# A change to a kernel

A Trainium2 kernel in Tile. Each change is traced through the code before it is run; then its result is given, and at the end why.

## The inputs

From the reference program:

~~~python
D_MODEL = 1024
BATCH = 1
SEQ = 1024
DEPTH = 2
N_MIXERS = 2
N_HY_LAYERS = (DEPTH + 1) // 2
N_AT_LAYERS = DEPTH // 2
HEAD_DIM = 64
D_MIX = D_MODEL
MEM_LEN = 256
MEM_HEADS = 4
D_MEM = MEM_HEADS * HEAD_DIM
D_MAIN = D_MIX - D_MEM
N_Q_HEADS = D_MAIN // HEAD_DIM
N_KV_HEADS = 4
GQA_GROUP = N_Q_HEADS // N_KV_HEADS
Q_BLOCK = 128
GRID_W = 64
ROPE_THETA = 10000.0
ROPE_AXIS_DIM = HEAD_DIM // 2
HY_ORDER = 2
HY_SHORT = 3
HY_BANDS = 16
HY_EMB = 1 + 2 * HY_BANDS
HY_FILT = 64
HY_DECAY_TARGET = 1e-2
HY_FAST_PCT = 0.3
HY_SLOW_PCT = 1.5
N_EXPERTS = 16
EC_CAPACITY_FACTOR = 2
EXPERT_FF = 768
NORM_EPS = 1e-6
D_IN_HY = 3 * D_MAIN + D_MEM
D_IN_AT = D_MAIN + 2 * N_KV_HEADS * HEAD_DIM + D_MEM
N_EVEN = (DEPTH + 1) // 2
N_ODD = DEPTH // 2
DN_ALPHA = (2.0 * DEPTH) ** 0.25
DN_BETA = (8.0 * DEPTH) ** -0.25
RNN_WIDTH = D_MODEL // 2
RNN_HEADS = 8
RNN_HEAD_DIM = RNN_WIDTH // RNN_HEADS
CONV_WIDTH = 4
RG_C = 8.0
MLA_HEADS = 8
MLA_NOPE = 64
MLA_ROPE = 32
MLA_V = 64
def setup_inputs(seed=0):
    out = dict(first_inputs(seed))
    for name, value in second_inputs(seed + 1).items():
        if name != "x":
            out[name + "_2"] = value
    return out
def setup_inputs(seed=0):
    import zlib
    import numpy as np
    out = dict(_drawn_inputs(seed))
    spreads = {}
    factors = {'ffn_norm_g': 2.925,
     'mem_norm_g': 8.0,
     'hy_filt_b1': 8.0,
     'hy_filt_b2': 8.0,
     'hy_filt_freq': 8.0,
     'at_q_norm_g': 8.0,
     'at_k_norm_g': 8.0,
     'ab_conv_b_2': 3.322,
     'ab_gate_a_b_2': 28.665,
     'ab_gate_x_b_2': 8.0,
     'mla_q_norm_2': 8.0,
     'mla_kv_norm_2': 8.0,
     'mla_w_uq_2': 2.734,
     'ssd_conv_b_2': 5.395,
     'ssd_norm_2': 2.978,
     'ssd_ln_b_2': 2.761}
    for name, (base, spread) in spreads.items():
        noise = np.random.default_rng([zlib.crc32(name.encode()), seed]).standard_normal(out[name].shape)
        drawn = base * np.exp(spread * noise) if base else spread * noise
        out[name] = __import__('jax').numpy.asarray(drawn.astype(out[name].dtype))
    for name, factor in factors.items():
        out[name] = (out[name] * factor).astype(out[name].dtype)
    return out
~~~

## The kernel

This version passes the check below. Parts that the changes do not touch are left out, as marked.

~~~python
from contextlib import ExitStack, contextmanager
import math
import numpy as np
import concourse.bass as bass
import concourse.bacc as bacc
import concourse.tile as tile
from concourse import mybir
F32 = mybir.dt.float32
F32R = mybir.dt.float32r
BF16 = mybir.dt.bfloat16
I32 = mybir.dt.int32
AF = mybir.ActivationFunctionType
OP = mybir.AluOpType
# ... lines 14 to 16 left out
P = 128
T = 1024
D = 1024
NT = T // P
KT = D // P
# ... lines 22 to 24 left out
def shape_constants():
# ... lines 26 to 58 left out
    cs, sn = np.cos(ang).astype(f), np.sin(ang).astype(f)
# ... lines 60 to 65 left out
class Kern:
    def __init__(self, ctx, tc, a):
# ... lines 68 to 70 left out
        self.dram = ctx.enter_context(tc.tile_pool(name="dram", bufs=1, space=DRAM))
        self.small = ctx.enter_context(tc.tile_pool(name="small", bufs=4))
# ... lines 73 to 75 left out
    def psum(self, name="acc", tag=None):
        tag = tag or name
        n, bufs = self.spec[tag]
        return self.ps.tile([P, 512 * n], F32, name=name, tag=tag, bufs=bufs)
    def pool(self, name, bufs, side=None):
# ... lines 81 to 83 left out
    def staged(self, side=None, n=2048, bufs=2):
        with self.pool("stage", bufs, side=side) as self.stage:
            self.stage_n = n
            yield
    def raw(self, k, n):
        return self.stage.tile([P, self.stage_n], F32, name="raw", tag="raw")[:, 0:k * n].rearrange("p (k n) -> p k n", k=k)
# ... lines 90 to 103 left out
    def split(self, hi, lo, src, hi_eng="act", lo_eng="dve"):
        nc = self.nc
        if hi_eng == "act":
            nc.scalar.activation(out=hi, in_=src, func=AF.Copy)
        else:
            nc.vector.tensor_copy(out=hi, in_=src)
        e = nc.vector if lo_eng == "dve" else nc.gpsimd
        e.tensor_tensor(out=lo, in0=src, in1=hi.bitcast(F32), op=OP.subtract)
    def rsqrt(self, v, n):
        V = self.nc.vector
# ... lines 114 to 116 left out
        V.tensor_scalar(out=y.bitcast(I32), in0=v.bitcast(I32), scalar1=1, scalar2=None, op0=OP.arith_shift_right)
        V.tensor_scalar(out=m, in0=v, scalar1=-0.5, scalar2=None, op0=OP.mult)
        V.tensor_scalar(out=y.bitcast(I32), in0=y.bitcast(I32), scalar1=-1.0, scalar2=float(0x5F3759DF), op0=OP.mult, op1=OP.add)
# ... lines 120 to 134 left out
        raw = self.small.tile([P, P], F32, name=name + "_r", tag="colraw", bufs=2)
# ... lines 136 to 144 left out
    def mm(self, out, lhsT, rhs, start, stop):
        self.nc.tensor.matmul(out=out, lhsT=lhsT, rhs=rhs, start=start, stop=stop)
    def norm_stats(self, src, junk, ss):
        self.nc.scalar.activation(out=junk, in_=src, func=AF.Square, accum_out=ss)
    def to_T(self, xn, hi, lo, t, tags=("tp", "tp")):
# ... lines 150 to 155 left out
    def mm3(self, ps, wh, wl, uh, ul, kt, n=1024, first=True, last=True):
        hs = [(o, min(512, n - o)) for o in range(0, n, 512)]
# ... lines 158 to 162 left out
def load_w(K, pool, W, c0, n, kt, name, lo_eng="dve", tag=None):
    kw = lambda x: dict(name=name + x, tag=tag + x) if tag else dict(name=name + x)
    hi = pool.tile([P, kt, n], F32R, **kw("h"))
    lo = pool.tile([P, kt, n], F32R, **kw("l"))
# ... lines 167 to 169 left out
        raw = K.raw(m, n)
        K.nc.sync.dma_start(out=raw, in_=wv[:, k:k + m])
        K.split(hi[:, k:k + m], lo[:, k:k + m], raw, lo_eng=lo_eng)
    return hi, lo
def weight_blocks(K, pool, W, c0, n, lo_eng="dve", bufs=2, tag=""):
# ... lines 175 to 181 left out
        hi = pool.tile([P, KT, P], F32R, name="wh", tag="wh" + tag, bufs=bufs)
        lo = pool.tile([P, KT, P], F32R, name="wl", tag="wl" + tag, bufs=bufs)
# ... lines 184 to 201 left out
        self.K = K
# ... lines 203 to 211 left out
class Hyena:
    def __init__(self, K):
        self.K, self.nc, self.a = K, K.nc, K.a
# ... lines 215 to 219 left out
        K, a = self.K, self.a
# ... lines 221 to 224 left out
        K, nc = self.K, self.nc
        hi = pool.tile([P, n], F32R, name=f"{name}{c0}h")
        lo = pool.tile([P, n], F32R, name=f"{name}{c0}l")
# ... lines 228 to 245 left out
        V, G = nc.vector, nc.gpsimd
# ... lines 247 to 265 left out
        V.tensor_tensor(out=d2, in0=rc[:, 512:256:-1], in1=rc[:, 0:256], op=OP.subtract)
        V.tensor_tensor(out=s2[:, 1:256], in0=dq[:, 255:0:-1], in1=dq[:, 257:512], op=OP.add)
# ... lines 268 to 273 left out
        K = self.K
# ... lines 275 to 288 left out
        K, mh, ml = self.K, self.mh, self.ml
# ... lines 290 to 321 left out
        K, nc, a = self.K, self.nc, self.a
        V = nc.vector
# ... lines 324 to 335 left out
        V.tensor_copy(out=vc, in_=pv[0:64, 0:3])
# ... lines 337 to 345 left out
        V.tensor_tensor(out=h2s[64:128], in0=s, in1=h2s[0:64].bitcast(F32), op=OP.subtract)
    def stream_block(self, cb, wh, wl, uh, ul, wk):
        K, nc = self.K, self.nc
# ... lines 349 to 357 left out
        K, nc, a = self.K, self.nc, self.a
# ... lines 359 to 370 left out
    def filter_in(self, g, o, h2s, wk, zp):
        K, nc, a = self.K, self.nc, self.a
        V = nc.vector
        w3 = a["hy_filt_w3"][0].rearrange("f (o d c) -> f o d c", o=2, d=2)[:, o, :, g * 256:(g + 1) * 256]
        raw = self.dp[o].tile([P, 2, 256], F32, name="w3r", tag="w3r")
        for q in range(2):
            nc.sync.dma_start(out=raw[q * 64:(q + 1) * 64], in_=w3)
        wh = self.dp[o].tile([P, 2, 256], F32R, name="w3h", tag="w3h")
        wl = self.dp[o].tile([P, 2, 256], F32R, name="w3l", tag="w3l")
# ... lines 380 to 383 left out
                d = self.dp[g % 2].tile([P, T], F32, name="dec", tag="dec", bufs=2)
# ... lines 385 to 387 left out
        for ci in range(2):
# ... lines 389 to 392 left out
            for d in range(2):
                ps = K.psum("filt")
                cs = slice(ci * P, (ci + 1) * P)
# ... lines 396 to 434 left out
        K = self.K
# ... lines 436 to 454 left out
        K, nc = self.K, self.nc
        V = nc.vector
# ... lines 457 to 483 left out
    def conv_out(self, g, o, z, Y, gate, wk, mixT):
        K, nc, mh, ml, ih, il = self.K, self.nc, self.mh, self.ml, self.ih, self.il
        V = nc.vector
        for ci in range(2):
            cs = slice(ci * P, (ci + 1) * P)
# ... lines 489 to 519 left out
            H = wk.tile([P, 513], F32, name="H", tag="H", bufs=1)
# ... lines 521 to 540 left out
def hyena_mixer(K, src, mixT, mems):
    a = K.a
    hy = Hyena(K)
    with K.pool("hyc", 1, side="right") as hc:
        h2s = hc.tile([P, T], F32R, name="h2s")
        hy.kw0 = hc.tile([P, 1], F32, name="kw0")
        K.nc.sync.dma_start(out=hy.kw0, in_=a["kw0"][:, :])
        with ExitStack() as st:
            st.enter_context(K.staged("right"))
            ent = lambda n, b: st.enter_context(K.pool(n, b, side="right"))
            wp, cvp, up = ent("w0", 2), ent("cv0", 2), ent("u0", 1)
# ... lines 552 to 555 left out
            W = a["hy_w_in"][0]
# ... lines 557 to 583 left out
def first_norm(K, pool, src, g, hi, lo, dst=None, each=None, bufs=8, gp=None, x0=None):
    nc, V = K.nc, K.nc.vector
# ... lines 586 to 603 left out
        V.tensor_scalar(out=ss, in0=ss, scalar1=1.0 / D, scalar2=EPS, op0=OP.mult, op1=OP.add)
# ... lines 605 to 614 left out
    V = K.nc.vector
    k = pool.tile([P, n], F32, name="ex_k", tag="ex_k")
    p = pool.tile([P, n], F32, name="ex_p", tag="ex_p")
    V.tensor_scalar(out=x, in0=x, scalar1=-87.0, scalar2=None, op0=OP.max)
    V.tensor_scalar(out=k, in0=x, scalar1=1.4426950408889634, scalar2=12582912.0, op0=OP.mult, op1=OP.add)
    V.tensor_scalar(out=k, in0=k, scalar1=12582912.0, scalar2=None, op0=OP.subtract)
    V.scalar_tensor_tensor(out=x, in0=k, scalar=-0.693359375, in1=x, op0=OP.mult, op1=OP.add)
    V.scalar_tensor_tensor(out=x, in0=k, scalar=2.12194440054690583e-4, in1=x, op0=OP.mult, op1=OP.add)
    V.tensor_scalar(out=p, in0=x, scalar1=1.0 / 5040, scalar2=1.0 / 720, op0=OP.mult, op1=OP.add)
    V.tensor_tensor(out=p, in0=p, in1=x, op=OP.mult)
    for c in (1.0 / 120, 1.0 / 24, 1.0 / 6, 0.5, 1.0):
        V.scalar_tensor_tensor(out=p, in0=p, scalar=c, in1=x, op0=OP.add, op1=OP.mult)
    V.tensor_scalar(out=k.bitcast(I32), in0=k, scalar1=127.0, scalar2=8388608.0, op0=OP.add, op1=OP.mult)
    V.scalar_tensor_tensor(out=x, in0=p, scalar=1.0, in1=k, op0=OP.add, op1=OP.mult)
class Mem:
    def __init__(self, K, layer):
        self.K, self.layer = K, layer
# ... lines 632 to 635 left out
        K = self.K
        raw = K.raw(4, 256)
        K.nc.sync.dma_start(out=raw, in_=self.d.rearrange("b p n -> p b n"))
# ... lines 639 to 645 left out
    def kv(self, pool, mt, wp, mem):
        K, a = self.K, self.K.a
        M = 256
        hi, lo = mem
        W = a["w_mem_kv"][self.layer]
# ... lines 651 to 654 left out
        for cb, (wh, wl) in enumerate(weight_blocks(K, wp, W, 0, 2, lo_eng="pool")):
# ... lines 656 to 661 left out
        wh, wl = load_w(K, mt, W, M, M, KT, "v", tag="v", lo_eng="pool")
# ... lines 663 to 686 left out
        K = self.K
# ... lines 688 to 696 left out
    def attend(self, wk, mixT, row0, pair, qs, tg, pk=None):
        K = self.K
# ... lines 699 to 750 left out
def pT(K, prob, ph, pl, tt, pool=None, off=()):
# ... lines 752 to 765 left out
def out_heads(K, pool, ph, pl, kv, dst, tag="tp", sums=None):
# ... lines 767 to 788 left out
class Moe:
    def __init__(self, K, layer):
        self.K, self.layer = K, layer
# ... lines 792 to 794 left out
        K, nc, a = self.K, self.K.nc, self.K.a
# ... lines 796 to 817 left out
        K = self.K
# ... lines 819 to 825 left out
    def mix_out(self, mixT, W, xsrc):
        K, nc, a = self.K, self.K.nc, self.K.a
# ... lines 828 to 830 left out
        with ExitStack() as st:
# ... lines 832 to 844 left out
            for t in range(NT):
                ts = slice(t * P, (t + 1) * P)
# ... lines 847 to 862 left out
    def route_tile(self, wk, h, t, project):
        K, nc = self.K, self.K.nc
        V = nc.vector
        ts = slice(t * P, (t + 1) * P)
# ... lines 867 to 875 left out
        for i, (c0, c1) in enumerate(zip(cuts, cuts[1:])):
            cs = slice(c0, c1)
# ... lines 878 to 890 left out
        V.tensor_scalar(out=ss, in0=ss, scalar1=1.0 / D, scalar2=EPS, op0=OP.mult, op1=OP.add)
# ... lines 892 to 896 left out
        V.tensor_reduce(out=lg, in_=ps[:, P:2 * P].rearrange("p (j e) -> p e j", j=4)[:, 0:NE], axis=AX.X, op=OP.add)
        mx = self.sp.tile([P, 1], F32, name="rmx", tag="rmx", bufs=2)
        V.tensor_reduce(out=mx, in_=lg, axis=AX.X, op=OP.max)
        V.tensor_scalar(out=self.e[:, t % 2], in0=lg, scalar1=mx, scalar2=rs, op0=OP.subtract, op1=OP.mult)
# ... lines 901 to 909 left out
    def affinities(self, t):
        K, V = self.K, self.K.nc.vector
# ... lines 912 to 914 left out
        V.tensor_reduce(out=sm, in_=e, axis=AX.X, op=OP.add)
        V.reciprocal(out=sm, in_=sm)
        sb = sm.rearrange("p (t o) -> p t o", o=1).broadcast_to([P, 2, NE])
        for j in range(2):
            hs = slice(j * 64, (j + 1) * 64)
            V.tensor_tensor(out=self.affp[hs, t // 2, j, :, 0:NE], in0=e[hs], in1=sb[hs], op=OP.mult)
        V.tensor_tensor(out=self.aff[:, t:t + 2], in0=e, in1=sb, op=OP.mult)
    def fall(self, src, s):
        V = self.K.nc.vector
# ... lines 924 to 934 left out
        V = self.K.nc.vector
        oth = self.sp.tile([n, CAP], F32, name="half", tag=f"half{n}", bufs=2)
        V.tensor_copy(out=oth, in_=top[n:2 * n])
        bit = self.sp.tile([n, CAP], F32, name="bitonic", tag=f"bitonic{n}", bufs=4)
        V.tensor_tensor(out=bit, in0=top[0:n], in1=oth[:, ::-1], op=OP.max)
# ... lines 940 to 942 left out
        self.K.nc.vector.tensor_tensor(out=bit, in0=a, in1=b[:, ::-1], op=OP.max)
# ... lines 944 to 1004 left out
    def raw(self, n, c, other=False):
        return (self.rawp2 if other else self.rawp).tile([P, 3072], F32, name="mwr", tag="mwr")[:, 0:n * c].rearrange("p (k c) -> p k c", k=n)
# ... lines 1007 to 1019 left out
    def accumulate(self, ps, parts, xh, xl, W, c):
# ... lines 1021 to 1023 left out
        for k0 in range(0, kt, n):
            wh, wl = self.load(W, k0, n, c)
# ... lines 1026 to 1122 left out
class Gqa:
    def __init__(self, K):
        self.K = K
    def tables(self, pool, tmp):
# ... lines 1127 to 1129 left out
        cs, sn = raw[:, 0].rearrange("p (t d) -> p t d", d=64), raw[:, 1].rearrange("p (t d) -> p t d", d=64)
# ... lines 1131 to 1133 left out
        self.st = pool.tile([P, NT, 2, 64], F32, name="rst")
# ... lines 1135 to 1142 left out
    def rotated(self, wk, ps, u, t):
# ... lines 1144 to 1146 left out
        A = 1 if u else 2
        H = 8 // A
# ... lines 1149 to 1172 left out
    def project(self, u, ws, wk, uh, ul, t):
        K, nc = self.K, self.K.nc
        ts = slice(t * P, (t + 1) * P)
# ... lines 1176 to 1279 left out
def layer_norm_out(K, wk, x, gb, bb, dst):
    nc, V = K.nc, K.nc.vector
    st = K.small.tile([P, 2, 6], F32, name="bst", tag="bst")
# ... lines 1283 to 1293 left out
class Ab:
# ... lines 1295 to 1303 left out
    def block(self, w, uh, ul, name):
        K = self.K
        wh, wl = w
# ... lines 1307 to 1309 left out
    def gate_weights(self, pool):
        K, nc, a = self.K, self.K.nc, self.K.a
        self.gw = {}
        for nm in ("a", "x"):
# ... lines 1314 to 1320 left out
            K.split(hi, lo, raw)
            self.gw[nm] = (hi, lo)
    def rnn(self, wk, wp, yT, uh, ul):
        K, nc, a = self.K, self.K.nc, self.K.a
        W = a["ab_w_in_2"][0]
        x_w, g_w = weight_blocks(K, wp, W, 0, 4, bufs=1, tag="x"), weight_blocks(K, wp, W, 512, 8, tag="g")
        for cb in range(4):
            h = self.recurrence(wk, cb, self.block(next(x_w), uh, ul, "xr"))
# ... lines 1329 to 1332 left out
            yT.store(cb, h)
        for cb in range(4):
# ... lines 1335 to 1337 left out
            yT.store(4 + cb, q)
    def recurrence(self, wk, cb, ps):
# ... lines 1340 to 1342 left out
        conv4(K, xr, ps, [self.cols[:, j * 4 + cb:j * 4 + cb + 1] for j in range(4)], self.cols[:, 16 + cb:17 + cb])
        xh = wk.tile([P, T], F32R, name="xrh", tag="xrh", bufs=1)
        xl = wk.tile([P, T], F32R, name="xrl", tag="xrl", bufs=1)
        K.split(xh, xl, xr, lo_eng="pool")
        r = {}
        for j, nm in enumerate(("a", "x")):
            ps = K.psum("rg")
            hi, lo = self.gw[nm]
            for q, (w, m) in enumerate(((hi, xh), (hi, xl), (lo, xh))):
                for o in range(0, T, 512):
                    K.mm(ps[:, o:o + 512], w[:, cb], m[:, o:o + 512], q == 0, q == 2)
            t = wk.tile([P, T], F32, name="rgt" + nm, tag="rgt" + nm)
            nc.scalar.activation(out=t, in_=ps, func=AF.Sigmoid, bias=self.cols[:, 20 + 4 * j + cb:21 + 4 * j + cb])
            r[nm] = t
        s = r["a"]
        nc.scalar.activation(out=s, in_=s, func=AF.Tanh, scale=self.c4[:, cb:cb + 1])
# ... lines 1359 to 1369 left out
    def mla_tables(self, pool, rp):
# ... lines 1371 to 1378 left out
        for n, o, w in (("q", 0, 256), ("kv", 256, 128)):
            nc.sync.dma_start(out=self.gl[:, o:o + w], in_=a[f"mla_{n}_norm_2"][0].rearrange("(o n) -> o n", o=1).broadcast_to([P, w]))
# ... lines 1381 to 1390 left out
        V.tensor_tensor(out=ang, in0=pt.rearrange("p (n o) -> p n o", o=1).broadcast_to([P, NT, 16]), in1=inv.rearrange("p (o f) -> p o f", o=1).broadcast_to([P, NT, 16]), op=OP.mult)
# ... lines 1392 to 1394 left out
    def mla_latent(self, w, wk, uh, ul, t):
        K, nc = self.K, self.K.nc
        V = nc.vector
        wh, wl = w
        ps = K.psum("mc", "mm")
        for j in range(2):
            ts = slice((t + j) * P, (t + j + 1) * P)
            K.mm3(ps[:, j * 512:j * 512 + 416], lambda k: uh[:, k, ts], lambda k: ul[:, k, ts], lambda k: wh[:, k], lambda k: wl[:, k], KT, n=416)
        c = wk.tile([P, 2, 416], F32, name="mc", tag="mc")
        nc.scalar.activation(out=c, in_=ps.rearrange("p (n c) -> p n c", n=2)[:, :, 0:416], func=AF.Copy)
        junk = wk.tile([P, 256], BF16, name="mj", tag="mj")
        ss = K.small.tile([P, 4], F32, name="mss", tag="mss")
        for j in range(2):
            nc.scalar.activation(out=junk, in_=c[:, j, 0:256], func=AF.Square, accum_out=ss[:, 2 * j:2 * j + 1], scale=1.0 / 16)
            nc.scalar.activation(out=junk[:, 0:128], in_=c[:, j, 256:384], func=AF.Square, accum_out=ss[:, 2 * j + 1:2 * j + 2], scale=float(128 ** -0.5))
# ... lines 1410 to 1416 left out
        tp = K.psum("cT", "rg")
# ... lines 1418 to 1420 left out
        ts = slice(t * P, (t + 2) * P)
        K.split(self.ch[:, :, ts], self.cl[:, :, ts], tp[:, 0:768].rearrange("p (b t) -> p b t", b=3))
    def rope(self, wk, x, t, n):
# ... lines 1424 to 1426 left out
        c = self.csn[:, t:t + 1].broadcast_to([P, n, 16])
        s = self.sn[:, t:t + 1].broadcast_to([P, n, 16])
# ... lines 1429 to 1433 left out
        G.tensor_tensor(out=x1, in0=x1, in1=a, op=OP.subtract)
        G.tensor_tensor(out=x2, in0=x2, in1=b, op=OP.add)
    def mla_heads(self, pools, rp, wk):
# ... lines 1437 to 1444 left out
        for t in range(NT):
            ts = slice(t * P, (t + 1) * P)
            ch, cl = self.ch[:, :, ts], self.cl[:, :, ts]
# ... lines 1448 to 1452 left out
            nc.scalar.activation(out=qf.rearrange("p (n h) d -> p n (h d)", n=2), in_=ps.rearrange("p (n c) -> p n c", n=2)[:, :, 0:384], func=AF.Copy)
# ... lines 1454 to 1458 left out
            nc.scalar.activation(out=kf[:, :, 0:64], in_=v[:, :, 0:64], func=AF.Copy)
            nc.gpsimd.tensor_copy(out=kf[:, :, 64:96], in_=self.kr[:, t:t + 1].broadcast_to([P, 8, 32]))
            K.split(self.v[:, t, :, 0:64], self.v[:, t, :, 64:128], v[:, :, 64:128])
            for src, dst, eng in ((qf, self.qT, "act"), (kf, self.kT, "dve")):
                for h0 in range(0, 8, 4):
# ... lines 1464 to 1466 left out
                    sv, dv = tp[0:96].rearrange("p (h t) -> p h t", h=4), dst[h0 // 4][0:96, :, ts]
                    if eng == "act":
                        nc.scalar.activation(out=dv, in_=sv, func=AF.Copy, scale=96.0 ** -0.5)
                    else:
                        nc.vector.tensor_copy(out=dv, in_=sv)
    def mla_attend(self, cp, wk, yT):
# ... lines 1473 to 1480 left out
        for h in range(8):
            qk = [wk.tile([96, T], F32R, name=n, tag=n) for n in ("aqh", "aql", "akh", "akl")]
            for s in (slice(0, T),) if h else (slice(0, 512), slice(512, T)):
                for i, x in ((2, self.kT), (0, self.qT)):
                    K.split(qk[i][:, s], qk[i + 1][:, s], x[h // 4][0:96, h % 4, s], lo_eng="pool" if h else "dve")
# ... lines 1486 to 1498 left out
    def mla_tile(self, wk, qk, t, idb, msk, sm):
# ... lines 1500 to 1502 left out
        ts = slice(t * P, n)
        parts = []
        for o in range(0, n, 512):
            e = max(o + 256, min(n, o + 512))
            ps = K.psum("as", "s")
            for q, (x, y) in enumerate(((qh, kh), (qh, kl), (ql, kh))):
                K.mm(ps[:, 0:e - o], x[:, ts], y[:, o:e], q == 0, q == 2 and e < n)
# ... lines 1510 to 1520 left out
        for j, (o, w, ps) in enumerate(parts):
            nc.scalar.activation(out=p[:, o:o + w], in_=ps[:, 0:w], func=AF.Exp, bias=mx[:, 2 * m - 2:2 * m - 1], accum_out=sm[:, j, t:t + 1])
        return p
    def mla_pT(self, p, pp, t):
        K = self.K
        ph, pl = pp
        cs = slice(t % 4 * P, (t % 4 + 1) * P)
        for k0 in range(0, t + 1, 4):
# ... lines 1529 to 1532 left out
            K.split(ph[:, k0:k0 + m, cs], pl[:, k0:k0 + m, cs], tp[:, 0:m * P].rearrange("p (k t) -> p k t", t=P))
    def mla_out(self, wk, yT, h, tg, ph, pl, sm):
        K, nc = self.K, self.K.nc
        gt = wk.tile([64, 512], F32, name="ag", tag="ag", bufs=1)
        dst = yT.piece(512 + h * 64, 512 + h * 64 + 64, tg * 512, (tg + 1) * 512)
        nc.sync.dma_start(out=gt, in_=dst)
# ... lines 1539 to 1544 left out
        nc.scalar.activation(out=r, in_=rp[0:64, 0:512], func=AF.Copy)
# ... lines 1546 to 1548 left out
        for k in range(nk):
            c0 = max(0, k - tg * 4) * P
            K.mm(po[:, c0:512], self.v[:, k, h], ph[:, k, c0:512], k == 0, False)
            K.mm(po[:, c0:512], self.v[:, k, h], pl[:, k, c0:512], False, k == nk - 1)
        o = wk.tile([64, 512], F32, name="aoh", tag="aoh", bufs=1)
        nc.scalar.activation(out=o, in_=po[64:128, 0:512], func=AF.Copy)
        nc.vector.tensor_tensor(out=o, in0=po[0:64, 0:512], in1=o, op=OP.add)
        nc.gpsimd.tensor_tensor(out=o, in0=o, in1=gt, op=OP.mult)
        nc.sync.dma_start(out=dst, in_=o)
class ProjNorm:
    def __init__(self, K, W, G, scale=None, mixed=False):
        self.K, self.W, self.G, self.scale, self.mixed = K, W, G, scale, mixed
        self.kt = W.shape[0] // (G * P)
        self.y0 = None
    def first_y(self, pool, yT):
# ... lines 1564 to 1567 left out
        K.split(*self.y0, raw)
    def weights(self, pools):
        K, nc, V = self.K, self.K.nc, self.K.nc.vector
        wv = self.W.rearrange("(g k p) c -> p g k c" if self.mixed else "(g p k) c -> p g k c", g=self.G, k=self.kt)
# ... lines 1572 to 1574 left out
        for q in range(self.G):
            for k in range(0, self.kt, m):
                raw = K.raw(m, D)
                nc.sync.dma_start(out=raw, in_=wv[:, q, k:k + m])
                for j in range(m):
                    i = q * self.kt + k + j
                    wh = where[i].tile([P, D], F32R, name=f"pwh{i}")
                    wl = where[i].tile([P, D], F32R, name=f"pwl{i}")
                    if self.scale is None:
                        K.split(wh, wl, raw[:, j], lo_eng="pool" if i % 6 > 3 else "dve")
                    else:
                        s = self.scale[:, i:i + 1]
                        nc.scalar.activation(out=wh, in_=raw[:, j], func=AF.Copy, scale=s)
                        V.scalar_tensor_tensor(out=wl, in0=raw[:, j], scalar=s, in1=wh.bitcast(F32), op0=OP.mult, op1=OP.subtract)
                    self.w.append((wh, wl))
    def run_y(self, wk, yT, t, q, bufs, parts=None):
# ... lines 1591 to 1596 left out
        for k0, k1 in parts or ((0, self.kt),):
# ... lines 1598 to 1601 left out
            K.split(xh[:, k0:k1], xl[:, k0:k1], raw[:, k0:k1])
        return xh, xl
    def run(self, wk, yT, xsrc, g, b, dst, factors=None, hi=None, lo=None, y_bufs=2, early=(), gp=None, first=1, banks=("out",), ahead=0):
# ... lines 1605 to 1607 left out
        hs, ys = {}, []
        for n, (i, q) in enumerate(steps):
            t = order[i]
            ts = slice(t * P, (t + 1) * P)
# ... lines 1612 to 1618 left out
            if not q:
                h = hs[i] = wk.tile([P, D], F32, name="pres", tag="pres", bufs=max(2, first))
                nc.sync.dma_start(out=h, in_=xsrc[ts, :])
                if factors is not None:
                    nc.scalar.activation(out=h, in_=h, func=AF.Copy, scale=ALPHA)
            h = hs[i]
# ... lines 1625 to 1632 left out
            if q == self.G - 1:
                layer_norm_out(K, wk, h, gb, bb, dst[ts, :])
                if hi is not None:
                    K.to_T(h, hi, lo, t, ("tp" if t % 2 else "yt", "sc"))
class Ssd:
# ... lines 1638 to 1642 left out
    def vectors(self, pool):
# ... lines 1644 to 1647 left out
        self.dcol = pool.tile([P, 16], F32, name="dcol")
        for q in range(2):
            K.nc.vector.tensor_copy(out=self.dcol[q * 64:(q + 1) * 64], in_=dsk[q * 64:(q + 1) * 64, q::2])
        self.csD = K.dram.tile([NT, 32, P], F32, name="cs_d")
        self.msk = pool.tile([P, P], F32, name="smsk")
        self.one = pool.tile([P, P], F32, name="one")
    def steps(self, pool, rp, wk, uh, ul):
        K, nc, a = self.K, self.K.nc, self.K.a
        V = nc.vector
        for n in ("dt", "cs", "dst", "dec"):
# ... lines 1658 to 1663 left out
        bias = K.bcast_row(rp, a["ssd_dt_bias_2"][0], 32, "dtb")
        al = K.bcast_row(rp, a["ssd_a_log_2"][0], 32, "alog")
        nc.scalar.activation(out=al, in_=al, func=AF.Exp)
        wh = rp.tile([P, KT, 32], F32R, name="wdth")
        wl = rp.tile([P, KT, 32], F32R, name="wdtl")
        K.split(wh, wl, w)
        dT = wk.tile([P, T], F32, name="cv", tag="cv")[0:32]
        for o in range(0, T, 512):
            ts = slice(o, o + 512)
            ps = K.psum("dtp", "sc")
            K.mm3(ps[0:32], lambda k: wh[:, k], lambda k: wl[:, k], lambda k: uh[:, k, ts], lambda k: ul[:, k, ts], KT, n=512)
            V.tensor_copy(out=dT[:, ts], in_=ps[0:32])
# ... lines 1676 to 1678 left out
        x = self.dec
        flat = lambda v: v.rearrange("p t h -> p (t h)")
        row = lambda v: v.rearrange("p (o h) -> p o h", o=1).broadcast_to([P, NT, 32])
        V.tensor_tensor(out=x, in0=ps[:, 0:256].rearrange("p (t h) -> p t h", h=32), in1=row(bias), op=OP.add)
        sp = softplus(K, rp, flat(x), 256, "dts")
        V.tensor_copy(out=flat(self.dt), in_=sp)
        V.scalar_tensor_tensor(out=x, in0=self.dt, scalar=-1.0, in1=row(al), op0=OP.mult, op1=OP.mult)
        ps = K.psum("csp", "sc")
        K.mm(ps[:, 0:256], self.msk, flat(x), True, True)
        K.mm(ps[:, 256:512], one, flat(x), True, True)
        V.tensor_copy(out=flat(self.cs), in_=ps[:, 0:256])
        d = flat(self.dst)
        V.tensor_tensor(out=d, in0=ps[:, 256:512], in1=flat(self.cs), op=OP.subtract)
        nc.scalar.activation(out=d, in_=d, func=AF.Exp)
        nc.scalar.activation(out=flat(self.dec), in_=ps[:, 256:512], func=AF.Exp)
        ct = wk.tile([P, T], F32, name="cv", tag="yg", bufs=1)[0:32].rearrange("p (t l) -> p t l", l=P)
        for t0 in range(0, NT, 4):
            tp = K.psum("csT", "tp")
            for t in range(4):
# ... lines 1698 to 1703 stand in the diff
        ps = K.psum(name, "mm")
        for a, b in cuts:
            K.mm3(ps[:, a:b], lambda k: wh[:, k], lambda k: wl[:, k], lambda k: self.u[0][:, k, a:b], lambda k: self.u[1][:, k, a:b], KT, n=b - a)
        return ps
    def weights(self, wp, w0):
# ... lines 1709 to 1717 stand in the diff
            bc(g)
# ... lines 1719 to 1733 stand in the diff
        conv4(K, out, ps, [self.cols[:, j * 24 + b:j * 24 + b + 1] for j in range(4)], self.cols[:, 96 + b:97 + b])
        K.nc.scalar.activation(out=out, in_=out, func=AF.Silu)
    def rows(self, src, emit):
        K = self.K
        for t0 in range(0, NT, 4):
            tp = K.psum("xsT", "tp")
            for t in range(4):
                K.transpose(tp[:, t * P:(t + 1) * P], src[:, (t0 + t) * P:(t0 + t + 1) * P])
            emit(t0, tp.rearrange("p (t c) -> p t c", c=P))
    def inputs(self, g, gp, xp, wk):
        nc = self.K.nc
        xT = gp.tile([P, 4, T], F32, name="xT", tag="xT")
        xs = [xp.tile([P, 4, 512], F32, name="xs", tag="xs") for i in range(2)]
        for j in range(4):
            self.conv(wk, g * 4 + j, xT[:, j])
            cs = slice(j * P, (j + 1) * P)
            def emit(t0, v):
                if g:
                    self.stepped(xs[t0 // 4][:, :, cs], v, t0, 4, g * 8 + 2 * j, 2)
# ... lines 1753 to 1758 stand in the diff
        dt = self.dt[:, t0:t0 + nt, h0:h0 + nh].rearrange("p t (h o) -> p t h o", o=1).broadcast_to([P, nt, nh, 64])
        self.K.nc.vector.tensor_tensor(out=heads(out), in0=heads(x), in1=dt, op=OP.mult)
    def maps(self, g, gp, wk):
        K, nc = self.K, self.K.nc
        bT = wk.tile([P, T], F32, name="cv", tag="cv", bufs=2)
        self.conv(wk, 16 + g, bT)
        b = gp.tile([P, NT, P], F32, name="b", tag="b")
        self.rows(bT, lambda t0, v: nc.scalar.activation(out=b[:, t0:t0 + 4], in_=v, func=AF.Copy))
        cT = gp.tile([P, T], F32, name="cT", tag="cT")
        self.conv(wk, 20 + g, cT)
        cb = gp.tile([P, NT, P], F32, name="cb", tag="cb")
        for c0 in range(0, NT, 4):
            ps = K.psum("cb", "sc")
            for c in range(4):
                ts = slice((c0 + c) * P, (c0 + c + 1) * P)
                K.mm(ps[:, c * P:(c + 1) * P], bT[:, ts], cT[:, ts], True, True)
# ... lines 1775 to 1804 stand in the diff
                if c:
                    for h in (h0, h0 + 1):
                        K.mm(own(h), H[:, h], e[:, h], True, False)
# ... lines 1808 to 1823 stand in the diff
            ps = self.block("z")
            o = wk.tile([P, T], F32, name="cv", tag="cv")
            nc.scalar.activation(out=o, in_=ps, func=AF.Silu)
            q = wk.tile([P, T], F32, name="yg", tag="yg", bufs=1)
            y, q = (o, q)
            nc.vector.tensor_tensor(out=y, in0=xT[:, j], in1=o, op=OP.mult)
            nc.sync.dma_start(out=yT[g][j * P:(j + 1) * P, :], in_=y)
            if j:
                nc.scalar.activation(out=q, in_=y, func=AF.Square)
                nc.vector.tensor_tensor(out=sq, in0=sq, in1=q, op=OP.add)
# ... lines 1834 to 1847 left out
    def run(self, uh, ul, yT, w0, early):
# ... lines 1849 to 1852 left out
        with ExitStack() as st:
            at = {n: st.enter_context(pool(n, 2 if n in ("sdx", "sds", "sdw", "sdk") else 1)) for n in names}
            sk, bp, cp, wp, wk = (at[n] for n in ("sds", "sdb", "sdc", "sdw", "sdk"))
            self.vectors(cp)
            self.w = self.weights(wp, w0)
            last = None
            for g in range(4):
                xT, xs = self.inputs(g, at["sdg%d" % (g % 2)], at["sdx"], wk)
                if g == 0:
                    with pool("sdp") as rp:
                        self.steps(cp, rp, wk, uh, ul)
                    for t in range(NT):
                        x = xs[t // 4][:, t % 4:t % 4 + 1]
                        self.stepped(x, x, t, 1, 0, 8)
                    early.close()
                    at["sdg1"] = st.enter_context(pool("sdg1"))
                m = self.maps(g, bp, wk)
                self.scan(g, sk, xT, xs, *m)
                if g:
                    self.gate(g - 1, wk, last, yT)
                last = xT
            self.gate(3, wk, last, yT)
def gqa_mixer(K, src, mixT, mems, x0, pk):
# ... lines 1876 to 1878 left out
    with ExitStack() as st:
        gqa.results(*[st.enter_context(K.pool(n, 1)) for n in ("att", "atv")])
        right = lambda n, b=1: K.pool(n, b, side="right")
        with K.staged("right", n=1024), right("w2", 2) as wp, K.pool("gtab", 1) as tp, K.pool("m1", 1) as mp, K.banks(qk=(1, 2), qkT=(1, 1), s=(1, 2), tp=(1, 3)):
            ws = gqa.weights(wp, 0)
            gqa.tables(tp, tp)
            with K.pool("u0", 1) as up, K.pool("gw", 2) as gp:
# ... lines 1886 to 1893 left out
                with K.pool("qs1", 2) as qp, K.pool("ma1", 1) as wk:
                    for pair, u in enumerate((2, 1)):
                        qs = mem.queries(qp, load_w(K, wp, a["at_w_in"][0], 1280 + pair * P, P, KT, "p"), uh, ul, "qk")
                        ws = gqa.weights(wp, u)
# ... lines 1898 to 1908 left out
def ffn(K, layer, mixT, src, st):
    a = K.a
    right = lambda n, b: K.pool(n, b, side="right")
    with right("exr", 4) as rp, right("moe", 1) as mp:
# ... lines 1913 to 1917 left out
        with K.banks(gate=(2, 1), up=(2, 1), down=(2, 1), tp=(1, 2)):
            pool = st.enter_context(K.pool(f"x0{layer}", 2))
# ... lines 1920 to 1922 left out
def recurrent_mla(K, hD, x2D, yT, x0):
    ab = Ab(K)
    a = K.a
    with ExitStack() as st:
        with K.staged("right", n=1024, bufs=3), K.pool("mlc", 1, side="right") as lp:
            with K.banks(mm=(2, 2), rg=(2, 1), tp=(1, 2)):
                with K.pool("rnw", 1) as wp, K.pool("u2", 1) as up, K.pool("abv", 1) as vp:
# ... lines 1930 to 1937 left out
                    with K.pool("rnk", 2) as wk:
                        ab.rnn(wk, wp, yT, uh, ul)
            ap = [st.enter_context(K.pool(f"mla{i}", 1)) for i in range(3)]
# ... lines 1941 to 1944 left out
def last_layer(K, yT, x2D, x3D, y3T, out, outer):
# ... lines 1946 to 1949 left out
    with K.pool("u3", 1, side="right") as up:
        early = ExitStack()
        fp = early.enter_context(K.pool("sdf", 1, side="right"))
        with K.banks(ordered=True, mm=(2, 2), tp=(1, 1), sc=(1, 2), yt=(1, 1)):
            with K.staged(n=1024), ExitStack() as st:
                pwa, py0, pwb, py1 = [st.enter_context(K.pool(n, 1)) for n in ("pwa", "py0", "pwb", "py1")]
                wk = st.enter_context(K.pool("pk1", 2))
                pn = ProjNorm(K, a["ab_w_out_2"][0], 1, mixed=True)
                pn.weights([(pwa, 7), (pwb, 1)])
                uh = up.tile([P, KT, T], F32R, name="uh3")
                ul = up.tile([P, KT, T], F32R, name="ul3")
                pn.run(wk, yT, x2D, a["ab_ln_g_2"][0], a["ab_ln_b_2"][0], x3D, hi=uh, lo=ul, early=(py0, py1), banks=("mm",))
# ... lines 1962 to 1968 stand in the diff
        gp = pools.pop(4)
        wk = st.enter_context(K.pool("pk2", 2, side="right"))
        pn = ProjNorm(K, a["ssd_w_out_2"][0], 4, nw)
        pn.first_y(ss, y3T)
        pn.weights([(p, 2) for p in pools])
        banks = [f"out{i}" for i in (2, 3, 0, 1)]
        def factors(q):
            if q == ssd.normed:
                ssd.norm(q, K.psum("ss", "out2"))
            return rs[:, q]
        pn.run(wk, y3T, x3D, a["ssd_ln_g_2"][0], a["ssd_ln_b_2"][0], out, factors=factors, y_bufs=5, gp=gp, first=3, banks=banks, ahead=2)
def body(ctx, tc, a, out):
# ... lines 1981 to 1985 left out
    with ExitStack() as st:
        x0 = pk = None
        for layer in range(2):
            mixT = Mixed(K, f"mixT{layer}")
            mixer(K, layer, h, mixT, mems, x0, pk)
            st.close()
            h, x0, pk = ffn(K, layer, mixT, h, st)
# ... lines 1993 to 2019 left out
~~~

## The check

Each version is built for the chip and then run in the instruction-level simulator with its race detector on. The run must end, and the outputs must be finite and agree with the reference within bounds. A version can fail by a data race, a semaphore race, a deadlock, NaN or inf, wrong values, a read of memory that it has not written, or a refusal by the build. The simulator fills memory that was never written with NaN and refuses most reads of bytes that still belong to an earlier tile. Tile gives a tile its slot at its first write; tiles of one tag take their slots in the order in which the code first writes them, while other ready work may be reordered; a deadlock over slots is found when the kernel is built. The race detector takes semaphore waits and drains, with what follows from them, as order. Queue order serves between TensorE's matmuls and transposes, except in the row-tile case below; on another engine it does not order a compute instruction's write after an earlier compute instruction's read, whatever the distance. It also counts as data races, when nothing orders them, two engines on one PSUM bank and 32-partition quadrant, reads included; two matmuls from different row tiles of one tiling mode into one bank and quadrant; and two Pool instructions in which different Q7 cores both read or both write the same 16 partitions, the cores being counted from each operand's start partition. A wait on an engine's compute instruction covers its earlier compute instructions. Most reads of SBUF or PSUM bytes last written under another tensor's name are refused, padding included.

## Change 1, to the kernel above

~~~diff
--- before.py
+++ after.py
@@ -1698,6 +1698,7 @@
                 K.transpose(tp[0:32, t * P:(t + 1) * P], self.cs[:, t0 + t])
             V.tensor_copy(out=ct[:, t0:t0 + 4], in_=tp[0:32].rearrange("p (t l) -> p t l", l=P))
         nc.sync.dma_start(out=self.csD.rearrange("t h l -> h t l"), in_=ct)
+        V.tensor_scalar(out=flat(self.cs), in0=flat(self.cs), scalar1=-1.0, scalar2=None, op0=OP.mult)
     def block(self, name, cuts=((0, T),)):
         K = self.K
         wh, wl = next(self.w)
@@ -1709,9 +1710,9 @@
         K, nc = self.K, self.K.nc
         W = K.a["ssd_w_in_2"][0].rearrange("(k p) c -> p k c", p=P)
         runs = []
-        x = lambda g: runs.extend([(2048 + g * 512, 2), (2048 + g * 512 + 256, 2)])
-        bc = lambda g: runs.extend([(4096 + g * P, 1), (4608 + g * P, 1)])
-        z = lambda g: runs.extend([(g * 512, 2), (g * 512 + 256, 2)])
+        x = lambda g: runs.extend(2048 + g * 512 + j * P for j in range(4))
+        bc = lambda g: runs.extend([4096 + g * P, 4608 + g * P])
+        z = lambda g: runs.extend(g * 512 + j * P for j in range(4))
         yield w0
         for g in range(4):
             x(g)
@@ -1719,15 +1720,13 @@
             if g:
                 z(g - 1)
         z(3)
-        runs[0] = 2048 + P, 1
-        for c0, n in runs:
-            raw = K.raw(KT, 2 * P)
-            nc.sync.dma_start(out=raw[:, :, 0:n * P], in_=W[:, :, c0:c0 + n * P])
-            for j in range(n):
-                hi = wp.tile([P, KT, P], F32R, name="wh", tag="wh")
-                lo = wp.tile([P, KT, P], F32R, name="wl", tag="wl")
-                K.split(hi, lo, raw[:, :, j * P:(j + 1) * P])
-                yield hi, lo
+        for c0 in runs[1:]:
+            raw = K.raw(KT, P)
+            nc.sync.dma_start(out=raw, in_=W[:, :, c0:c0 + P])
+            hi = wp.tile([P, KT, P], F32R, name="wh", tag="wh")
+            lo = wp.tile([P, KT, P], F32R, name="wl", tag="wl")
+            K.split(hi, lo, raw)
+            yield hi, lo
     def conv(self, wk, b, out):
         K = self.K
         ps = self.block("xbc", ((0, T),) if b else ((512, T), (0, 384), (384, 512)))
@@ -1753,6 +1752,7 @@
                 else:
                     nc.scalar.activation(out=xs[t0 // 4][:, :, cs], in_=v, func=AF.Copy)
             self.rows(xT[:, j], emit)
+            nc.scalar.activation(out=xT[:, j], in_=xT[:, j], func=AF.Copy, scale=self.dcol[:, g * 4 + j:g * 4 + j + 1])
         return xT, xs
     def stepped(self, out, x, t0, nt, h0, nh):
         heads = lambda v: v.rearrange("p t (h d) -> p t h d", h=nh)
@@ -1775,30 +1775,46 @@
             nc.vector.tensor_tensor(out=cb[:, c0:c0 + 4], in0=ps.rearrange("p (c l) -> p c l", l=P),
                                     in1=self.msk.rearrange("p (o l) -> p o l", o=1).broadcast_to([P, 4, P]), op=OP.mult)
         return b, cT, cb
+    def chunk(self, g, wk, c, xs, b, cT, cb):
+        K, nc = self.K, self.K.nc
+        V = nc.vector
+        hs = slice(g * 8, g * 8 + 8)
+        ts = slice(c * P, (c + 1) * P)
+        m = wk.tile([P, 8, P], F32, name="csr", tag="csr")
+        nc.sync.dma_start(out=m, in_=self.csD[c, hs].rearrange("(o h) l -> o h l", o=1).broadcast_to([P, 8, P]))
+        x = xs[c // 4][:, c % 4].rearrange("p (h d) -> p h d", h=8)
+        st = e = None
+        if c < NT - 1:
+            xd = wk.tile([P, 8, 64], F32, name="xd", tag="xd")
+            V.tensor_tensor(out=xd, in0=x, in1=self.dst[:, c, hs].rearrange("p (h o) -> p h o", o=1).broadcast_to([P, 8, 64]), op=OP.mult)
+            st = K.psum("st", "yt")
+            K.mm(st, b[:, c], xd.rearrange("p h d -> p (h d)"), True, True)
+        if c:
+            e = wk.tile([P, 8, P], F32, name="ecr", tag="ecr")
+            nc.scalar.activation(out=e, in_=m, func=AF.Exp)
+            V.tensor_tensor(out=e, in0=e, in1=cT[:, ts].rearrange("p (o l) -> p o l", o=1).broadcast_to([P, 8, P]), op=OP.mult)
+        for h in range(8):
+            nc.scalar.activation(out=m[:, h], in_=m[:, h], func=AF.Exp, bias=self.cs[:, c, g * 8 + h:g * 8 + h + 1])
+        V.scalar_tensor_tensor(out=m, in0=m, scalar=1.0, in1=cb[:, c:c + 1].broadcast_to([P, 8, P]), op0=OP.min, op1=OP.mult)
+        return x, st, e, m
     def scan(self, g, wk, xT, xs, b, cT, cb):
         K, nc = self.K, self.K.nc
         V = nc.vector
         hs = slice(g * 8, g * 8 + 8)
-        per = lambda v, n: v.rearrange("p (h o) -> p h o", o=1).broadcast_to([P, 8, n])
         H = None
+        ready = self.chunk(g, wk, 0, xs, b, cT, cb)
         for c in range(NT):
             ts = slice(c * P, (c + 1) * P)
-            m = wk.tile([P, 8, P], F32, name="csr", tag="csr")
-            nc.sync.dma_start(out=m, in_=self.csD[c, hs].rearrange("(o h) l -> o h l", o=1).broadcast_to([P, 8, P]))
-            x = xs[c // 4][:, c % 4].rearrange("p (h d) -> p h d", h=8)
+            x, st, e, m = ready
             if c < NT - 1:
-                xd = wk.tile([P, 8, 64], F32, name="xd", tag="xd", bufs=1)
-                V.tensor_tensor(out=xd, in0=x, in1=per(self.dst[:, c, hs], 64), op=OP.mult)
-                st = K.psum("st", "yt")
-                K.mm(st, b[:, c], xd.rearrange("p h d -> p (h d)"), True, True)
-            if c:
-                e = wk.tile([P, 8, P], F32, name="ecr", tag="ecr", bufs=1)
-                nc.scalar.activation(out=e, in_=m, func=AF.Exp)
-                V.tensor_tensor(out=e, in0=e, in1=cT[:, ts].rearrange("p (o l) -> p o l", o=1).broadcast_to([P, 8, P]), op=OP.mult)
-            for h in range(8):
-                V.tensor_scalar(out=m[:, h], in0=m[:, h], scalar1=self.cs[:, c, g * 8 + h:g * 8 + h + 1], scalar2=0.0, op0=OP.subtract, op1=OP.min)
-            nc.scalar.activation(out=m, in_=m, func=AF.Exp)
-            V.tensor_tensor(out=m, in0=m, in1=cb[:, c:c + 1].broadcast_to([P, 8, P]), op=OP.mult)
+                sv = st.rearrange("p (h d) -> p h d", h=8)
+                Hn = wk.tile([P, 8, 64], F32, name="H", tag="H")
+                if c == 0:
+                    V.tensor_copy(out=Hn, in_=sv)
+                else:
+                    V.tensor_tensor(out=Hn, in0=H, in1=self.dec[:, c, hs].rearrange("p (h o) -> p h o", o=1).broadcast_to([P, 8, 64]), op=OP.mult)
+                    V.tensor_tensor(out=Hn, in0=Hn, in1=sv, op=OP.add)
+                ready = self.chunk(g, wk, c + 1, xs, b, cT, cb)
             yd = K.psum("yd", "sc")
             for h0 in range(0, 8, 2):
                 own = lambda h: yd[h % 2 * 64:h % 2 * 64 + 64, h0 // 2 * P:(h0 // 2 + 1) * P]
@@ -1808,16 +1824,8 @@
                 for h in (h0, h0 + 1):
                     K.mm(own(h), x[:, h], m[:, h], not c, True)
             if c < NT - 1:
-                sv = st.rearrange("p (h d) -> p h d", h=8)
-                Hn = wk.tile([P, 8, 64], F32, name="H", tag="H")
-                if c == 0:
-                    V.tensor_copy(out=Hn, in_=sv)
-                else:
-                    V.tensor_tensor(out=Hn, in0=H, in1=per(self.dec[:, c, hs], 64), op=OP.mult)
-                    V.tensor_tensor(out=Hn, in0=Hn, in1=sv, op=OP.add)
                 H = Hn
-            for j in range(4):
-                V.scalar_tensor_tensor(out=xT[:, j, ts], in0=xT[:, j, ts], scalar=self.dcol[:, g * 4 + j:g * 4 + j + 1], in1=yd[:, j * P:(j + 1) * P], op0=OP.mult, op1=OP.add)
+            V.tensor_tensor(out=xT[:, :, ts], in0=xT[:, :, ts], in1=yd.rearrange("p (j l) -> p j l", j=4), op=OP.add)
     def gate(self, g, wk, xT, yT):
         K, nc = self.K, self.K.nc
         for j in range(4):
@@ -1962,7 +1970,7 @@
                 w0 = load_w(K, fp, a["ssd_w_in_2"][0], 2048, P, KT, "w0")
             ss = outer.enter_context(K.pool("ssc", 1))
             ssd = Ssd(K, ss, rs)
-            with K.staged():
+            with K.staged(n=1024):
                 ssd.run(uh, ul, y3T, w0, early)
     with K.staged(), K.banks(ordered=True, **{f"out{i}": (2, 1) for i in range(4)}), ExitStack() as st:
         pools = [st.enter_context(K.pool(f"pn2{i}", 1)) for i in range(9)]
~~~

### Trace

1. The hunks, in order.
- `steps`: appends an in-place negation of `self.cs`.
- `weights`: `runs` becomes single 128-column starts, `runs[1:]` is loaded, and `K.raw(KT, P)` replaces `K.raw(KT, 2 * P)`; tags `raw`, `wh`, `wl`.
- `inputs`: ScalarE scales `xT[:, j]` in place by a `dcol` column.
- New `chunk`: tags `csr`, `xd`, `ecr` (the last two lose `bufs=1`), PSUM tag `yt`. The decay mask becomes Exp with bias, followed by min and mult.
- `scan`: the `Hn` update moves up, chunk c+1 is prepared ahead, and the `xT` update becomes one add.
- `last_layer`: the stage is `n=1024`.

2. Weights. `runs` begins 2048, 2176, 2304, 2432, 4096, 4608. The old code yielded `w0` (column 2048), then `(2176, 1)`, then 2304 and 2432. The new `runs[1:]` starts at 2176 and gives the same sequence. For `z(0)` both versions give 0, 128, 256, 384. `K.raw(8, 128)` takes 1024 elements of a 1024-element stage tile and is written whole by the DMA. Other `K.raw` users inside `steps` lie in left-out lines; the printed `w` there is split into 8×32 elements.

3. Space. The stage falls from 2×8 KiB to 2×4 KiB, a saving of 8 KiB. Pool `sds` has 2 buffers, so `xd` grows by 2 KiB and `ecr` by 4 KiB. The net change is −2 KiB.

4. Is `dcol` written before the new scale reads it? `self.vectors(cp)` writes both halves before the `g` loop. The columns run from 0 to 15 of `[P, 16]`. The scale follows `self.rows(xT[:, j], emit)` in program order, so Tile orders it after the transposes read the unscaled data, and `xs` stays unscaled. The later add pairs `xT[:, j, ts]` with `yd[:, j*128:(j+1)*128]`, as the old loop did, and it has one PSUM input. The result is D·x + y, unchanged.

5. Negating `cs`. The readers of positive `cs` in `steps` are the `dst` subtraction and the transposes into `ct`, all written before the negation. `csD` is filled from `ct` and keeps positive-convention values. `steps` runs once, at `g == 0`. The only printed later reader is the bias in `chunk`, so the exponent is cs_l − cs_s, where l is the free index and s the partition. The sign is right.

6. PSUM tag `yt` has one slot (`yt=(1, 1)`). Trip c=0: `chunk(0)` writes st0, `V.tensor_copy(out=Hn, in_=sv)` reads it, then `chunk(1)` writes st1 once st0 is released. Trip c=3: Hn reads st3, then st4 is written. Trip c=6: `chunk(7)` makes no `st`. Each release depends only on earlier code, so no cycle forms.

7. SBUF slots. For `csr`, m0 and m1 are both live at trip 0; m2 is written in trip 1 and needs m0's readers, the yd0 matmuls of trip 0. For `ecr`, e1 comes in trip 0, e2 in trip 1, and e3 in trip 2 after the yd1 matmuls. For `H`, Hn0 comes in trip 0 and Hn1 in trip 1 reads Hn0. Hn2 in trip 2 needs Hn0's slot, whose last readers are the trip-1 matmuls. Two slots suffice for each tag. `H = Hn` still follows the matmuls, so yd of chunk c uses the state entering c. In `chunk`, `e` reads `m` before the in-place Exp overwrites it, an order Tile guards.

8. Operands. The bias is a `[128,1]` fp32 SBUF column. The `scalar_tensor_tensor` has two SBUF inputs, both starting at partition 0. The `yd` matmul flags are unchanged.

9. The removed clamp. The old line was `op0=OP.subtract, op1=OP.min` with `scalar2=0.0` before the Exp, so no argument exceeded 0. The new line is `func=AF.Exp, bias=self.cs[...]` with no bound. `x = -dt * exp(a_log)` is negative and `cs` is its masked running sum over 128 positions, so it falls along the chunk. For l < s, the half that `msk` in `cb` discards, cs_l − cs_s is positive: the sum of dt·A over positions l+1 to s. fp32 exp overflows above about 88.7. With l=0 and s=127, this happens when the mean dt·A over 127 positions exceeds 0.70.

10. Does it exceed 0.70? The draws of `ssd_a_log_2` and `ssd_dt_bias_2` are not printed. `dt` is the softplus of a 1024-term projection of a layer-normed input plus the bias, for 32 heads over 8 chunks. One head in one chunk is enough. For example, A=8 with mean dt=0.1 gives 127×0.8 ≈ 102, past the limit, while A=1 with dt=0.05 gives about 6. With 256 head-chunk pairs, and the passing code spending eight VectorE instructions per chunk on the clamp, at least one overflow is probable but cannot be computed.

11. What follows an overflow? The Trainium skill, "ScalarE: Activation LUTs", states that the profile stage clamps out-of-range inputs; for exp it lists special results only for NaN and infinite inputs. The Trainium skill does not say what a finite argument of 102 yields in the simulator; plain fp32 evaluation writes +inf into `m[:, h]`. The next line is `op0=OP.min, op1=OP.mult` with `scalar=1.0`: min(inf, 1) = 1, and 1 times the masked zero of `cb` is 0. The min comes before the multiply, so inf×0 never forms. On the kept half, min(exp(d), 1) equals exp(min(d, 0)). The final values therefore match the old ones, and the outputs stay finite. The infinity exists only in `m`, between the ScalarE write and the VectorE read.

12. Weighing. Races, slot cycles, unwritten reads and space close in steps 2 to 8. The riskiest new access is the unbounded Exp into `m`. The check requires that the run end and that the outputs be finite and agree. The infinity of step 10 is removed by `op0=OP.min` with `scalar=1.0` before any multiply or matmul sees it, since `m` has no other reader in between. What remains open is a simulator stop on a non-finite value written or read on the way, which the listed failure "NaN or inf" could cover, and which depends on unprinted input sizes. The printed lines show no fault certain on every run: the overflow is conditional and its effect is closed by the min. Against that, the condition in step 9 is likely met, and an inf written to SBUF and read back by VectorE is itself a non-finite value turning up on the way. That fault, if counted, is met at the first overflowing head, before any output exists. The forecast is that the transient infinity is produced and counted, with a pass as the close alternative.

Verdict before the run: it produces NaN or inf (chance of passing: 45 in 100).

### Result

The version produced NaN or inf.

~~~text
NonfiniteError: dt.float32@csr_30307_set:[[1024, 128], [1, 128]]_acted has 2710 nonfinite elements, 16.54052734375%
~~~

## Trying a fix

Steps 9 to 12 found it: tensor `csr` is `m`, row pitch 1024 = 8 × 128, and the pattern's 128 × 128 is one head's `m[:, h]`. Of its 16384 elements, 2710 (16.54%) are nonfinite at the write. The bound must precede Exp.

~~~diff
--- before.py
+++ after.py
@@ -1794,4 +1794,5 @@
             nc.scalar.activation(out=e, in_=m, func=AF.Exp)
             V.tensor_tensor(out=e, in0=e, in1=cT[:, ts].rearrange("p (o l) -> p o l", o=1).broadcast_to([P, 8, P]), op=OP.mult)
+        V.scalar_tensor_tensor(out=m, in0=self.cs[:, c, hs].rearrange("p (h o) -> p h o", o=1).broadcast_to([P, 8, P]), scalar=-1.0, in1=m, op0=OP.mult, op1=OP.min)
         for h in range(8):
             nc.scalar.activation(out=m[:, h], in_=m[:, h], func=AF.Exp, bias=self.cs[:, c, g * 8 + h:g * 8 + h + 1])
~~~

The new line makes `m` the lesser of cs_l and cs_s, so adding the negated `cs` gives at most 0 and Exp cannot overflow. Entries already below cs_s are unchanged. `e` reads `m` earlier and Tile keeps that order. No tile or byte is added. The remaining risks are a later fault in the reordered scan that the stop hid and an unprinted reader of positive `cs`; steps 5 to 8 make both unlikely. Chance of passing: 88 in 100.

The patched version passed the check.

The pass confirms that with the argument held at or below 0 no nonfinite value appears, and that the reordered scan, slots and 1024-element stage hold; the patched version was not run on a chip. The patch cures the fault. It gives up part of the change: one wide VectorE instruction per chunk returns where eight stood before, and the later `op0=OP.min` with `scalar=1.0` is now redundant. The other printed Exps on `cs` values take non-positive arguments.

## Why change 1 failed

The deciding rule comes from the message: the simulator stops at a non-finite activation result, before the later `op0=OP.min` with `scalar=1.0` can run. The original kernel was protected by `op1=OP.min` with `scalar2=0.0` ahead of its Exp.

The Trainium skill, "ScalarE: Activation LUTs", says out-of-range inputs are clamped to ±max, whereas the message reports non-finite results. On a chip either inf or a huge value becomes 1 through the min and 0 through the mask in `cb`, so likely only the checker objects (not run).

The trace in hindsight. The forecast was right. Step 9 holds and decides the case: the clamp before the Exp was gone; 88.7/127 ≈ 0.70 recounts. Step 10 rested on a guess, since the draws of `ssd_a_log_2` and `ssd_dt_bias_2` are not printed; the run settles that the overflow occurs. The doubt of steps 11 and 12, whether a transient infinity stops the run, is settled: it is reported at the activation's output, before the min. Step 2 left the other `K.raw` users in `steps` to left-out lines; the patched version passes with the same stage size. Step 11's claim that the outputs stay finite despite the infinity was not run to the end.

To carry over. When a clamp is moved from before an Exp to after it, check that the Exp's argument stays in range over the whole tile, the masked half included: a positive cumulative difference above about 88.7 overflows fp32, and the simulator stops at the activation's result before any later min.
